# A change to a kernel

A Trainium2 kernel in Tile. Each change is traced through the code before it is run; then its result is given, and at the end why.

## The inputs

From the reference program:

~~~python
D_MODEL = 1024
BATCH = 1
SEQ = 256
DEPTH = 2
DEC_BATCH = 8
DEC_SEQ = 8
PAST_LEN = 2048
PAGE_SIZE = 128
GLA_HEADS = 4
GLA_DK = D_MODEL // 8
GLA_DV = D_MODEL // 4
GLA_GATE_RANK = 16
GLA_GATE_NORM = 16.0
GLA_CHUNK = 64
RWKV_HEAD = 64
RWKV_HEADS = D_MODEL // RWKV_HEAD
RWKV_WIDTH = RWKV_HEADS * RWKV_HEAD
RWKV_DECAY_LORA = 64
RWKV_A_LORA = 64
RWKV_G_LORA = 128
RWKV_GN_EPS = 64e-5
LRU_WIDTH = D_MODEL
LRU_BLOCKS = 8
LRU_BLOCK = LRU_WIDTH // LRU_BLOCKS
LRU_C = 8.0
CONV_W = 4
SSD_INNER = D_MODEL
SSD_HEADDIM = 64
SSD_HEADS = SSD_INNER // SSD_HEADDIM
SSD_GROUPS = 2
SSD_STATE = 128
SSD_CHUNK = 64
SSD_CONV_CH = SSD_INNER + 2 * SSD_GROUPS * SSD_STATE
D_FF = -(-8 * D_MODEL // (3 * 256)) * 256
NORM_EPS = 1e-6
GLA_COLS = 2 * GLA_HEADS * GLA_DK + 2 * GLA_HEADS * GLA_DV + GLA_GATE_RANK
RWKV_COLS = 3 * RWKV_WIDTH + RWKV_DECAY_LORA + RWKV_A_LORA + RWKV_G_LORA
IN0 = GLA_COLS + RWKV_COLS
MIX0 = GLA_HEADS * GLA_DV + RWKV_WIDTH
~~~

The reference program's inputs, by name, type and shape:

~~~text
x_prompt: float32 [1, 256, 1024]
x_sample: float32 [8, 8, 1024]
state_gla: float32 [8, 4, 128, 256]
state_rwkv: float32 [8, 16, 64, 64]
state_rwkv_shift: float32 [8, 3328]
state_lru: float32 [8, 1024]
state_lru_conv: float32 [8, 3, 1024]
state_ssd: float32 [8, 16, 64, 128]
state_ssd_conv: float32 [8, 3, 1536]
w_in0: float32 [1024, 6416]
gla_w_a2: float32 [16, 512]
gla_b_a: float32 [512]
gla_g_norm: float32 [256]
rwkv_mu: float32 [3328]
rwkv_w0: float32 [1024]
rwkv_w2: float32 [64, 1024]
rwkv_a0: float32 [1024]
rwkv_a2: float32 [64, 1024]
rwkv_g2: float32 [128, 1024]
rwkv_k_k: float32 [1024]
rwkv_k_a: float32 [1024]
rwkv_r_k: float32 [16, 64]
rwkv_ln_w: float32 [1024]
rwkv_ln_b: float32 [1024]
w_out0: float32 [2048, 1024]
w_in1: float32 [1024, 4624]
lru_conv_w: float32 [4, 1024]
lru_conv_b: float32 [1024]
lru_w_r: float32 [8, 128, 128]
lru_b_r: float32 [8, 128]
lru_w_i: float32 [8, 128, 128]
lru_b_i: float32 [8, 128]
lru_lambda: float32 [1024]
ssd_conv_w: float32 [4, 1536]
ssd_conv_b: float32 [1536]
ssd_dt_bias: float32 [16]
ssd_a_log: float32 [16]
ssd_d: float32 [16]
ssd_norm_w: float32 [1024]
w_out1: float32 [2048, 1024]
g_mix: float32 [2, 1024]
g_ffn: float32 [2, 1024]
w_ffn_gate: float32 [2, 1024, 2816]
w_ffn_up: float32 [2, 1024, 2816]
w_ffn_down: float32 [2, 2816, 1024]
g_final: float32 [1024]
~~~

## The kernel

This version passes the check below. Parts that the changes do not touch are left out, as marked.

~~~python
import math
from contextlib import ExitStack
import concourse.bass as bass
import concourse.tile as tile
from concourse import mybir
from concourse._compat import with_exitstack
from concourse.masks import make_identity
F32 = mybir.dt.float32
F32R = mybir.dt.float32r
I32 = mybir.dt.int32
AF = mybir.ActivationFunctionType
OP = mybir.AluOpType
AX = mybir.AxisListType
PSUM = bass.MemoryType.PSUM
P = 128
D = 1024
KD = 8
NP_ = 256
NS = 64
NT = 320
NB = 8
DFF = 2816
KF = DFF // P
R0 = 3088
GAMMA = math.exp(-0.5)
LNEXP = "natural_log_exp_and_others"
class Net:
    def __init__(self, ctx, tc, A, O):
        self.ctx, self.tc, self.nc, self.A, self.O = ctx, tc, tc.nc, A, O
        self.n = 0
        self.cst = ctx.enter_context(tc.tile_pool(name="cst", bufs=1))
        self.wp = ctx.enter_context(tc.tile_pool(name="wp", bufs=1))
        self.xp = ctx.enter_context(tc.tile_pool(name="xp", bufs=1))
        self.sp = ctx.enter_context(tc.tile_pool(name="sp", bufs=1))
        self.ps = ctx.enter_context(tc.tile_pool(name="ps", bufs=1, space=PSUM))
        self.dr = ctx.enter_context(tc.tile_pool(name="dr", bufs=1, space=bass.MemoryType.DRAM))
        self.NSP = 8
        self.dq = self.nc.sync
# ... lines 39 to 42 left out
    def t(self, pool, shape, tag, bufs=1, dt=F32):
        return pool.tile(list(shape), dt, name=self.nm(tag), tag=tag, bufs=bufs)
    def acc(self):
        return self.t(self.ps, [P, 512], "acc", self.NACC)
    def mx(self):
        return self.t(self.ps, [P, 512], "mx", self.NMX)
# ... lines 49 to 57 left out
    def act(self, out, in_, f, scale=1.0, bias=None):
        if bias is None:
            self.nc.scalar.activation(out, in_, f, scale=scale)
        else:
            self.nc.scalar.activation(out, in_, f, scale=scale, bias=bias)
    def tt(self, out, a, b, op, eng=None):
        (eng or self.nc.vector).tensor_tensor(out, a, b, op=op)
    def stt(self, out, a, s, b, op0, op1):
        self.nc.vector.scalar_tensor_tensor(out, a, s, b, op0=op0, op1=op1)
    def mm(self, out, l, r, start=True, stop=True):
        self.nc.tensor.matmul(out, l, r, start=start, stop=stop)
    def tr(self, out, in_):
        k = in_.shape[0]
        self.nc.tensor.transpose(out, in_, self.ident[:k, :k])
# ... lines 72 to 74 left out
    def consts(self):
        nc, c = self.nc, self.cst
        self.ident = self.t(c, [P, P], "ident")
        make_identity(nc, self.ident)
        self.one = self.t(c, [P, 1], "one")
        nc.gpsimd.memset(self.one, 1.0)
        self.ones = self.t(c, [P, P], "ones")
        nc.gpsimd.memset(self.ones, 1.0)
        self.eps = {}
        for v in (1e-6, 1e-5, 64e-5):
# ... lines 85 to 90 stand in the diff
        raw = self.t(pool, [rows, P], tag + "r")
        at, r = {}, 0
        for name, ap, n in specs:
            self.dq.dma_start(out=raw[r:r + n, :], in_=ap)
            at[name] = (r, n)
            r += n
        ps = self.mx()
        self.tr(ps[:, :rows], raw[:rows, :])
        col = self.t(pool, [P, rows], tag + "c")
        nc.vector.tensor_copy(col, ps[:, :rows])
        return {k: col[:, a:a + n] for k, (a, n) in at.items()}
    def split(self, src):
        s = self.t(self.sp, [P, 2, NT], "sp", self.NSP, F32R)
        self.act(s[:, 0, :], src, AF.Copy)
        self.tt(s[:, 1, :], src, s[:, 0, :].bitcast(F32), OP.subtract)
        return s
    def wload(self, w, r0, nk, c0, nc_):
        raw = self.t(self.wp, [P, 8, P], "wraw", 3)
        hi = self.t(self.wp, [P, 8, P], "whi", 2, F32R)
        lo = self.t(self.wp, [P, 8, P], "wlo", 2, F32R)
# ... lines 111 to 115 left out
    def lin(self, acc, w, r0, xs, c0, nc_=P, start=True, stop=True):
        n = len(xs)
        for k0 in range(0, n, 8):
            nk = min(8, n - k0)
            hi, lo = self.wload(w, r0 + k0 * P, nk, c0, nc_)
            for k in range(nk):
                x = xs[k0 + k]
                a = start and k0 + k == 0
                z = stop and k0 + k == n - 1
                o = acc[:nc_, :NT]
                self.mm(o, hi[:, k, :nc_], x[:, 0, :], a, False)
                self.mm(o, hi[:, k, :nc_], x[:, 1, :], False, False)
                self.mm(o, lo[:, k, :nc_], x[:, 0, :], False, z)
    def rstd(self, sq, n, eps, out):
        ps = self.mx()
        for i, s in enumerate(sq):
# ... lines 132 to 187 stand in the diff
                hid.append(z)
            for m in range(KD):
                ad = self.acc()
                self.lin(ad, wd, 0, hid, m * P)
                self.tt(self.x[:, m, :], self.x[:, m, :], ad[:, :NT], OP.add)
    def out_proj(self, w, chunks, xd=None):
        for i in range(0, len(chunks), 8):
            xs = [self.split(c) for _, c in chunks[i:i + 8]]
# ... lines 196 to 203 left out
    def final(self, g):
        nc, O = self.nc, self.O
        with self.tc.tile_pool(name="fin", bufs=1) as p:
            ssum = self.t(p, [P, NT], "nsum", 1)
            for c in range(KD):
                if c == 0:
                    self.act(ssum, self.x[:, c, :], AF.Square)
                else:
                    sq = self.t(p, [P, NT], "nsq", 2)
# ... lines 213 to 234 left out
    def masks0(self, pool):
# ... lines 236 to 251 left out
        bo = self.t(pool, [P, P], "bones")
        nc.gpsimd.memset(bo, 0.0)
        for b in (0, 64):
            nc.gpsimd.memset(bo[b:b + 64, b:b + 64], 1.0)
        self.bones = bo
        self.eye = self.t(pool, [P, 32, 8], "eye")
        e1 = self.t(self.sp, [P, 640], "sp", self.NSP)[:, :256].rearrange("p (s c) -> p s c", c=8)
        for d, e in enumerate((self.eye, e1)):
            nc.gpsimd.memset(e, 0.0)
            for r in range(0, P, 32):
                x = e[r:r + 32]
                self.sel(x, [[1, 32], [-1, 8]], -16 * (r // 64) - 8 * d, 0, 1.0, OP.not_equal)
                self.sel(x, [[0, 32], [0, 8]], -16 if d else 15, 1 if d else -1)
        self.tt(self.eye, self.eye, e1, OP.add, nc.gpsimd)
        self.rst = self.t(pool, [P, NT], "rst")
        nc.gpsimd.memset(self.rst, 1.0)
        nc.gpsimd.memset(self.rst[:, 0:NP_:64], 0.0)
# ... lines 269 to 285 stand in the diff
                sp.append((n, A['rwkv_' + n].rearrange("(n p) -> n p", p=P), 8))
# ... lines 287 to 293 stand in the diff
            self.omu = self.t(p, [P, 26], "omu")
            nc.vector.tensor_scalar(self.omu, p0['mu'], -1.0, 1.0, op0=OP.mult, op1=OP.add)
            self.hw0, self.ha0, self.hka, self.oka = (self.t(p, [P, 8], n) for n in ("hw0", "ha0", "hka", "oka"))
# ... lines 297 to 325 stand in the diff
            self.lora, self.sgl = lora, sg
            mix, gla = [], []
            parts = getattr(self, 'parts', 'rwkv gla out')
            G = self.gla_front(h, W)
            q = self.rwkv_front(0, h, W)
            for i in range(4):
                mix += self.rwkv_back(q)
                if i < 3:
                    q = self.rwkv_front(i + 1, h, W)
                gla += self.gla_head(i, G, h, W)
            self.shift_out()
            if hasattr(self, 'dbg'):
                for i, t in enumerate(gla):
                    nc.sync.dma_start(out=self.dbg[i * P:(i + 1) * P, :], in_=t)
                for i, t in enumerate(mix):
                    nc.sync.dma_start(out=self.dbg[1024 + i * P:1024 + (i + 1) * P, :], in_=t)
# ... lines 342 to 362 stand in the diff
        return self.t(self.m0, [P, 512], "b2", 5)
    def rwkv_front(self, quarter, h, W):
        q = type("Quarter", (), {})()
        q.n = quarter
        t = lambda tag, w, n=1: self.t(self.m0, [P, 2, w], tag, n)
        q.AR = t("AR", 640).rearrange("p m (c a t) -> p m c a t", c=5, a=2)
        q.BKt = t("BKt", 640).rearrange("p m (c k) -> p m c k", c=5)
        q.SV = t("SV", 640).rearrange("p m (c k) -> p m c k", c=5)
        q.G = t("G", 640).rearrange("p m (c h t) -> p m c h t", c=5, h=2)
        q.GA = self.t(self.m0, [P, 64, 32], "GA", 1)
        q.GS = self.t(self.m0, [P, 2, 2, 64], "GS", 1)
# ... lines 374 to 387 stand in the diff
            self.nc.vector.tensor_scalar(kn[:, i, :], z[:, :NT], 1e-24, None, op0=OP.max)
        self.act(kn, kn, AF.Ln)
        self.act(kn, kn, AF.Exp, -0.5)
        for i in range(2):
            self.rwkv_pair(q, quarter * 2 + i, i, h, W, kr[i], kn[:, i, :])
# ... lines 393 to 397 left out
        return self.rwkv_norm(q)
    def rwkv_pair(self, q, m, i, h, W, kr, kn):
# ... lines 400 to 426 stand in the diff
        IW, Wp = cu, sg
        nc.vector.tensor_copy(q.wc[:, i, 0:4], Wt[:, 63:NP_:64])
# ... lines 429 to 445 stand in the diff
        self.stt(r, r, col('r_k'), kr, OP.mult, OP.mult)
        z = self.mx()
        self.mm(z[:, :NT], self.bones, r)
        self.tt(q.bv[:, i, :], z[:, :NT], v, OP.mult)
        for lo, n in ((0, 4), (4, 1)):
            z = self.mx()
            for c in range(lo, lo + n):
                self.tr(z[:, (c - lo) * P:(c - lo + 1) * P], BK[:, c, :, :].rearrange("p a t -> p (a t)"))
# ... lines 454 to 458 left out
        for lo, n in ((0, 4), (4, 1)):
# ... lines 460 to 494 left out
    def rwkv_inverse_s(self, q):
# ... lines 496 to 499 left out
        us, U, X, xr, T = (t[:64, 0:32], t[:32, 64:128], t[:32, 128:192], t[:, 192:208], t[:32, 256:320])
        nc.vector.tensor_reduce(us.rearrange("p (g t) -> p g t", t=8),
                                q.GS[0:64].rearrange("p m h (b t) -> p (m h) t b", t=8), axis=AX.X, op=OP.add)
        self.dq.dma_start(out=usd.rearrange("m h s t -> s (m h) t"), in_=us.rearrange("p (g t) -> p g t", t=8))
        self.dq.dma_start(out=U, in_=usd.rearrange("m h (b s) t -> (m h b) (s t)", s=8))
        v = lambda x: x.rearrange("p (s t) -> p s t", t=8)
        self.solve(v(U), v(X), T, 8)
        self.dq.dma_start(out=xsd.rearrange("m h (b s) t -> (m h b) (s t)", s=8), in_=X)
# ... lines 508 to 515 left out
    def rwkv_inverse(self, q):
        nc = self.nc
        U = self.t(self.m0, [P, 32, 32], "U", 1)
        X = self.t(self.m0, [P, 32, 8], "X", 1)
        T = self.t(self.m0, [P, 256], "T", 1)
# ... lines 521 to 532 left out
        XT = U.rearrange("p t s -> p (t s)")[:, :256].rearrange("p (t g) -> p t g", g=32)
        nc.vector.transpose(XT, X.rearrange("p s t -> p t s"))
        q.Tt = Tt = self.t(self.m0, [P, 2, 4, 64], "Tt", 1)
        for a in range(2):
            for b in range(2):
                src = XT[a * 64 + b * 32:a * 64 + b * 32 + 32].rearrange("p t (b g h) -> p h g b t", b=2, h=2)
# ... lines 539 to 582 left out
    def rwkv_prompt(self, q):
        nc = self.nc
        S = None
        for c in range(4):
# ... lines 587 to 606 left out
            if c:
                tmp = self.t(self.m0, [P, 2, 64], "rw", 2)
# ... lines 609 to 618 left out
        self.dq.dma_start(out=self.O[3][0, q.n * 4:q.n * 4 + 4].rearrange("h v k -> v h k"),
                            in_=o.rearrange("v (h k) -> v h k", k=64))
    def rwkv_sample(self, q):
        nc, A, O = self.nc, self.A, self.O
# ... lines 623 to 682 left out
    def rwkv_norm(self, q):
        nc, p0 = self.nc, self.p0
        yc, sq = (self.t(self.m0, [P, 2, NT], "fn", 2) for _ in range(2))
# ... lines 686 to 697 left out
        for i in range(2):
# ... lines 699 to 703 left out
            wg = self.t(self.m0, [P, P], "wg", 1)
# ... lines 705 to 726 left out
    def stack(self, src, first):
        t = self.g1_(F32R)
        v = t[:, :256].rearrange("p (b a t) -> p b a t", b=NB, a=4)
        hi, lo = (v[:, :, 0::2], v[:, :, 1::2]) if first else (v[:, :, 0:2], v[:, :, 2:4])
# ... lines 731 to 733 left out
        for a in range(2):
            self.tt(lo[:, :, a], s, hi[:, :, 0].bitcast(F32), OP.subtract)
        return t
    def g1_(self, dt=F32):
        return self.t(self.m0, [P, NT], "gg", self.NG1, dt)
    def gla_front(self, h, W):
        nc, A, O, p0 = self.nc, self.A, self.O, self.p0
        self.masks_gla(self.l0)
        hgn = self.t(self.l0, [P, 2], "hgn")
# ... lines 743 to 751 stand in the diff
            z = self.mx()
            ba = p0['b_a'][:, i:i + 1]
            self.mm(z[:, :NT], a2[:, i * P:(i + 1) * P], al)
# ... lines 755 to 762 left out
    def gla_head(self, i, G, h, W):
        nc, A, O = self.nc, self.A, self.O
        b, hgn = G
        b = b[:, i]
        E1, E2, E3 = self.g1_(), self.g1_(), self.g1_()
        self.act(E1, b, AF.Exp, 1.0 / 16)
        self.act(E2, b, AF.Exp, -1.0 / 16)
        for lo, hi, n, l in ((0, NP_, 4, 64), (NP_, NT, NB, 8)):
            x = b[:, lo:hi].rearrange("p (c t) -> p c t", t=l)
            self.tt(E3[:, lo:hi].rearrange("p (c t) -> p c t", t=l), x[:, :, l - 1:l].to_broadcast([P, n, l]), x,
# ... lines 773 to 785 stand in the diff
        self.mm(z[:64, NP_:NT], kd[:, NP_:NT], qd[:, NP_:NT])
        PT = self.PT[i % 2]
        nc.vector.copy_predicated(PT[:, :NP_], self.mkg[:, :NP_], z[:, :NP_])
# ... lines 789 to 798 stand in the diff
        kt = self.t(self.m0, [P, 256], "gkt", 1).rearrange("p (g k) -> p g k", g=2)
        z = self.mx()
        y = self.mx()
        for j in range(2):
            for g in range(2):
                self.tr(z[:, g * 256 + j * P:g * 256 + j * P + P], v[j][:, g * P:(g + 1) * P])
            self.tr(y[:64, j * P:(j + 1) * P], v[j][:, NP_:NT])
        self.act(vt, z.rearrange("p (g v) -> p g v", g=2), AF.Copy)
# ... lines 807 to 834 left out
        self.dq.dma_start(out=O[2][0, i], in_=S[4])
# ... lines 836 to 846 left out
        for b4 in range(4):
            S0 = self.t(self.m0, [P, 2, 256], "S0", 3)
            self.dq.dma_start(out=S0, in_=sd[b4, i])
            for g in range(2):
                c0 = NP_ + (g * 4 + b4) * 8
# ... lines 852 to 862 left out
        for j in range(2):
            self.act(o[j], Z[j][:, :NT], AF.Copy)
        sq = [self.g1_(), self.g1_()]
        for j in range(2):
            self.act(sq[j], o[j], AF.Square)
        self.tt(sq[0], sq[0], sq[1], OP.add, nc.gpsimd)
        r = sq[1]
        self.rstd([sq[0]], 256, 1e-5, r)
        res = []
# ... lines 872 to 882 stand in the diff
    def softplus(self, pool, out, u):
        nc = self.nc
        r, n = u.shape
# ... lines 886 to 925 left out
    def g1(self, dt=F32):
        return self.t(self.m1, [P, NT], "g1", self.NG1, dt)
    NG1, NS4 = 14, 13
    def s4(self):
        return self.t(self.m1, [P, 1024], "s4", self.NS4)
    def conv(self, acc, ch, n, w, b, pad, out):
        nc = self.nc
# ... lines 933 to 977 stand in the diff
            self.masks1(p)
            self.hbr, self.hbi, self.hnw = (self.t(p, [P, 8], n) for n in ("hbr", "hbi", "hnw"))
            for dst, n in ((self.hbr, 'br'), (self.hbi, 'bi'), (self.hnw, 'nw')):
                nc.vector.tensor_scalar(dst, p1[n], 0.5, None, op0=OP.mult)
            nl, pl = self.t(p, [P, 8], "nl"), self.t(p, [P, 8], "pl")
            with tc.tile_pool(name="spl", bufs=1) as q:
                nc.vector.tensor_scalar(nl, p1['lam'], -1.0, None, op0=OP.mult)
# ... lines 985 to 988 left out
            v16 = self.t(p, [16, 2], "v16")
            for i, n in enumerate(('ssd_dt_bias', 'ssd_a_log')):
                self.dq.dma_start(out=v16[:, i:i + 1], in_=A[n].rearrange("(h a) -> h a", a=1))
            self.act(v16[:, 1:2], v16[:, 1:2], AF.Exp)
            nc.vector.tensor_scalar(v16[:, 1:2], v16[:, 1:2], -1.0, None, op0=OP.mult)
            self.v16 = v16
            self.dcol = self.t(p, [P, 8], "dcol")
            for hh in range(2):
                self.dq.dma_start(out=self.dcol[hh * 64:hh * 64 + 64],
                                    in_=A['ssd_d'].rearrange("(m a) -> a m", a=2)[hh].partition_broadcast(64))
# ... lines 999 to 1015 stand in the diff
                s = self.ssd_front(h, W)
            if 'lru' in parts:
                lru = [self.lru_front(n, h, W) for n in range(8)]
                self.lru_out()
            if 'ssd' in parts:
                ssd = self.ssd_back(s, h, W)
# ... lines 1022 to 1024 left out
            if hasattr(self, 'dbg'):
                for i, t in enumerate(lru):
                    nc.sync.dma_start(out=self.dbg[i * P:(i + 1) * P, :], in_=t)
                for i, t in enumerate(ssd):
                    nc.sync.dma_start(out=self.dbg[1024 + i * P:1024 + (i + 1) * P, :], in_=t)
            if 'out' in parts:
                self.out_proj(A['w_out1'], [(0, c) for c in lru] + [(1024, c) for c in ssd])
# ... lines 1032 to 1039 stand in the diff
        for nm_, b in (('lru_w_r', self.hbr), ('lru_w_i', self.hbi)):
            w = self.t(self.m1, [P, P], "lrw", 2)
            self.dq.dma_start(out=w, in_=A[nm_][n])
            z = self.mx()
            self.mm(z[:, :NT], w, xc)
            t = self.g1()
            self.act(t, z[:, :NT], AF.Tanh, 0.5, col(b))
            th.append(t)
        r, i = th
        av, e = self.g1(), self.g1()
        self.act(av, r, AF.Exp, col(self.nl), col(self.nl))
        self.act(r, r, AF.Tanh, col(self.pl), col(self.pl))
        self.act(e, av, AF.Square)
        self.stt(e, e, 1.0, r, OP.add, OP.mult)
        self.act(e, e, AF.Sqrt)
# ... lines 1055 to 1061 stand in the diff
        nc.vector.tensor_tensor_scan(hs, av, i, 0.0, op0=OP.mult, op1=OP.add)
# ... lines 1063 to 1071 stand in the diff
        self.act(s, s, AF.Tanh, 0.044715 * math.sqrt(2.0 / math.pi))
# ... lines 1073 to 1086 stand in the diff
        pl = self.m1
# ... lines 1088 to 1096 stand in the diff
        nc.vector.tensor_tensor_scan(cs, self.rs16, u, 0.0, op0=OP.mult, op1=OP.add)
        nc.vector.tensor_copy(R[32:48], cs)
        cl = u
        for lo, hi, n, l in ((0, NP_, 4, 64), (NP_, NT, NB, 8)):
            x = cs[:, lo:hi].rearrange("p (c t) -> p c t", t=l)
            self.tt(cl[:, lo:hi].rearrange("p (c t) -> p c t", t=l), x[:, :, l - 1:l].to_broadcast([16, n, l]), x,
                    OP.subtract)
# ... lines 1104 to 1110 left out
        self.dq.dma_start(out=csd.rearrange("c h t -> h c t"), in_=cs.rearrange("h (c t) -> h c t", t=64))
        self.dq.dma_start(out=ecd, in_=ec)
        self.dq.dma_start(out=dwd, in_=dw)
# ... lines 1114 to 1119 left out
        self.dq.dma_start(out=q.Ls.rearrange("p h t -> p (h t)"),
                            in_=csd[4].rearrange("h t -> (h t)").partition_broadcast(64))
# ... lines 1122 to 1127 left out
        ps = self.mx()
# ... lines 1129 to 1133 left out
        ps = self.mx()
# ... lines 1135 to 1137 left out
        self.act(dec, ps[:, :64].rearrange("p (c h) -> p c h", c=4), AF.Exp)
        for x, tk, r in ((q.L[0], TK[:, 0, 32:48], P), (q.L[1], TK[:, 1, 32:48], P), (q.Ls, TK[:64, 2, 32:48], 64)):
            self.tt(x, x, tk.unsqueeze(2).to_broadcast([r, 16, 64]), OP.subtract)
# ... lines 1141 to 1148 stand in the diff
            self.act(t, y, AF.Tanh, 0.5)
            o = self.t(pool, [P, NT], tag, bufs)
            self.stt(t, t, 1.0, y, OP.add, OP.mult)
            self.act(o, t, AF.Copy, 0.5)
# ... lines 1153 to 1222 left out
        for hf in range(2):
# ... lines 1224 to 1228 left out
        self.dq.dma_start(out=O[7][0].rearrange("(m a) e s -> (a e) m s", a=2), in_=o)
        return q
    def stack1(self, s, first):
        t = self.g1(F32R)
        v = t[:, :256].rearrange("p (b a t) -> p b a t", b=NB, a=4)
        hi, lo = (v[:, :, 0::2], v[:, :, 1::2]) if first else (v[:, :, 0:2], v[:, :, 2:4])
# ... lines 1235 to 1240 left out
    def ssd_back(self, q, h, W):
        out = []
        for gr in range(2):
            ys, ss = [], None
            for m in range(gr * 4, gr * 4 + 4):
                y = self.ssd_pair(q, m, h, W)
                ys.append(y)
                sq = self.g1()
# ... lines 1249 to 1259 left out
    def ssd_pair(self, q, m, h, W):
        nc, A, O = self.nc, self.A, self.O
        gr = m // 4
        N = self.s4().rearrange("p (b s) -> p b s", b=NB)
        self.dq.dma_start(out=N, in_=A['state_ssd'][:, 2 * m:2 * m + 2].rearrange("b a e s -> (a e) b s"))
        T = self.s4().rearrange("p (b s) -> p b s", b=NB)
        for hf in range(2):
# ... lines 1267 to 1270 left out
        I = self.mx()
# ... lines 1272 to 1274 left out
        for b in range(NB):
            c0 = NP_ + b * 8
# ... lines 1277 to 1300 left out
        st = self.g1(F32R)
        self.act(st[:, :256], z[:, :256], AF.Copy)
        for g in range(2):
            z = self.mx()
            self.mm(z, st[:, g * P:(g + 1) * P], q.Bx[gr][:, g].rearrange("p b s -> p (b s)"))
            for b4 in range(4):
                b = g * 4 + b4
# ... lines 1308 to 1328 stand in the diff
    n.ffn(1, g['f1'])
    n.final(g['fin'])
_INS = ['x_prompt', 'x_sample', 'state_gla', 'state_rwkv', 'state_rwkv_shift', 'state_lru', 'state_lru_conv',
        'state_ssd', 'state_ssd_conv', 'w_in0', 'gla_w_a2', 'gla_b_a', 'gla_g_norm', 'rwkv_mu', 'rwkv_w0',
        'rwkv_w2', 'rwkv_a0', 'rwkv_a2', 'rwkv_g2', 'rwkv_k_k', 'rwkv_k_a', 'rwkv_r_k', 'rwkv_ln_w', 'rwkv_ln_b',
        'w_out0', 'w_in1', 'lru_conv_w', 'lru_conv_b', 'lru_w_r', 'lru_b_r', 'lru_w_i', 'lru_b_i', 'lru_lambda',
        'ssd_conv_w', 'ssd_conv_b', 'ssd_dt_bias', 'ssd_a_log', 'ssd_d', 'ssd_norm_w', 'w_out1', 'g_mix', 'g_ffn',
# ... lines 1336 to 1339 left out
def kernel(**inputs):
# ... lines 1341 to 1344 left out
    arrays, A, O = {}, {}, []
    for name in _INS:
        a = _np.ascontiguousarray(inputs[name])
        arrays[f"in_{name}_dram"] = a
        A[name] = nc.dram_tensor(f"in_{name}_dram", a.shape, mybir.dt.from_np(a.dtype), kind="ExternalInput").ap()
    for i, shape in enumerate(_OUTS):
        O.append(nc.dram_tensor(f"out_{i}_dram", shape, F32, kind="ExternalOutput").ap())
# ... lines 1352 to 1355 left out
~~~

## The check

Each version is built for the chip and then run in the instruction-level simulator with its race detector on. The run must end, and the outputs must be finite and agree with the reference within bounds. A version can fail by a data race, a semaphore race, a deadlock, NaN or inf, wrong values, a read of memory that it has not written, or a refusal by the build. The simulator fills memory that was never written with NaN and refuses most reads of bytes that still belong to an earlier tile. Tile gives a tile its slot at its first write; tiles of one tag take their slots in the order in which the code first writes them, while other ready work may be reordered; a deadlock over slots is found when the kernel is built.

## Change 1, to the kernel above

~~~diff
--- before.py
+++ after.py
@@ -85,6 +85,27 @@
             e = self.t(c, [P, 1], f"eps{len(self.eps)}")
             nc.gpsimd.memset(e, v)
             self.eps[v] = e
+    def rows_in(self, out, rows):
+        ps = self.mx()
+        n = rows.shape[0]
+        for r0 in range(0, n, P):
+            k = min(P, n - r0)
+            s = self.t(self.cst, [P, P], "rows", 3)
+            self.dq.dma_start(out=s[:k], in_=rows[r0:r0 + k])
+            self.tr(ps[:, r0:r0 + k], s[:k])
+        self.nc.vector.tensor_copy(out, ps[:, :n])
+    def rows_out(self, cols, *dst):
+        n = cols.shape[1]
+        for r0 in range(0, n, P):
+            k = min(P, n - r0)
+            ps = self.mx()
+            self.tr(ps[:k, :P], cols[:, r0:r0 + k])
+            s = self.t(self.cst, [P, P], "rows", 3)
+            self.nc.vector.tensor_copy(s[:k], ps[:k, :P])
+            for c0, rows in dst:
+                lo, hi = max(r0, c0), min(r0 + k, c0 + rows.shape[0])
+                if lo < hi:
+                    self.dq.dma_start(out=rows[lo - c0:hi - c0], in_=s[lo - r0:hi - r0])
     def params(self, pool, tag, specs):
         nc = self.nc
         rows = sum(s[2] for s in specs)
@@ -132,56 +153,75 @@
             self.mm(ps[:, :NT], self.ones, s, i == 0, i == len(sq) - 1)
         self.act(out, ps[:, :NT], AF.Ln, 1.0 / n, self.eps[eps])
         self.act(out, out, AF.Exp, -0.5)
-    def norm(self, pool, x, g):
+    def norm(self, tmp, x, g, room, first):
         nc = self.nc
-        ssum = self.t(pool, [P, NT], "nsum", 1)
+        h = type("Normed", (), {})()
+        h.raw, h.first, h.tmp = [], first, tmp
+        ssum = tmp()
         for c in range(KD):
+            s = room()
+            self.act(s[:, 0, :], x[:, c, :], AF.Copy, g[:, c:c + 1])
+            self.stt(s[:, 1, :], x[:, c, :], g[:, c:c + 1], s[:, 0, :].bitcast(F32), OP.mult, OP.subtract)
+            h.raw.append(s)
             if c == 0:
                 self.act(ssum, x[:, c, :], AF.Square)
             else:
-                sq = self.t(pool, [P, NT], "nsq", 2)
+                sq = tmp()
                 self.act(sq, x[:, c, :], AF.Square)
                 if c < KD - 1:
                     self.tt(ssum, ssum, sq, OP.add, nc.gpsimd)
-        r = self.t(pool, [P, NT], "nr", 1)
-        self.rstd([ssum, sq], D, 1e-6, r)
-        out = []
+        h.r = tmp()
+        self.rstd([ssum, sq], D, 1e-6, h.r)
+        h.x = []
         for c in range(KD):
-            h = self.t(pool, [P, NT], "nh", 2)
-            self.stt(h, x[:, c, :], g[:, c:c + 1], r, OP.mult, OP.mult)
-            out.append(self.split(h))
-        return out
+            t = tmp()
+            self.stt(t, x[:, c, :], g[:, c:c + 1], h.r, OP.mult, OP.mult)
+            h.x.append(self.split(t))
+        return h
+    def proj(self, h, w, c0, n=P):
+        a = self.acc()
+        if h.first == 0:
+            self.lin(a, w, 0, h.x, c0, n)
+            return a[:n, :NT]
+        h.first -= 1
+        self.lin(a, w, 0, h.raw, c0, n)
+        t = h.tmp()[:n]
+        self.tt(t, a[:n, :NT], h.r[:n], OP.mult)
+        return t
     def new_x(self):
         return self.t(self.xp, [P, KD, NT], "x")
-    def load_x(self):
+    def load_x(self, pool):
         nc, A = self.nc, self.A
         self.x = self.new_x()
-        with self.tc.tile_pool(name="xin", bufs=1) as p:
-            raws = []
+        raws = []
+        for hf in range(2):
             for g, (src, n) in enumerate(((A['x_prompt'][0, 0:128, :], 128), (A['x_prompt'][0, 128:256, :], 128),
                                           (A['x_sample'].rearrange("b t d -> (b t) d"), 64))):
-                r = self.t(p, [P, D], f"xin{g}")
-                nc.sync.dma_start(out=r[:n, :], in_=src)
+                r = self.t(pool, [P, 512], f"xin{g}", 2)
+                nc.sync.dma_start(out=r[:n, :], in_=src[:, hf * 512:hf * 512 + 512])
                 raws.append((r, n))
-            for c in range(KD):
-                ps = self.acc()
-                for g, (r, n) in enumerate(raws):
-                    self.tr(ps[:, g * P:g * P + n], r[:n, c * P:(c + 1) * P])
-                nc.vector.tensor_copy(self.x[:, c, :], ps[:, :NT])
+        return raws
+    def turn_x(self, raws):
+        for c in range(KD):
+            ps = self.acc()
+            for g in range(3):
+                r, n = raws[c // 4 * 3 + g]
+                self.tr(ps[:, g * P:g * P + n], r[:n, c % 4 * P:(c % 4 + 1) * P])
+            self.nc.vector.tensor_copy(self.x[:, c, :], ps[:, :NT])
     def ffn(self, layer, g):
         nc, A = self.nc, self.A
         wg, wu, wd = (A[n][layer] for n in ('w_ffn_gate', 'w_ffn_up', 'w_ffn_down'))
         with self.tc.tile_pool(name=f"ffn{layer}", bufs=1) as p:
-            h = self.norm(p, self.x, g)
+            h = self.norm(lambda: self.t(p, [P, NT], "ft", 8), self.x, g,
+                          lambda: self.t(p, [P, 2, NT], "fr", 8, F32R), 4)
             hid = []
             for m in range(KF):
-                ag, au = self.acc(), self.acc()
-                self.lin(ag, wg, 0, h, m * P)
-                self.lin(au, wu, 0, h, m * P)
+                ag = self.proj(h, wg, m * P)
+                au = self.proj(h, wu, m * P)
                 s = self.t(p, [P, NT], "fs", 2)
-                self.act(s, ag[:, :NT], AF.Silu)
+                self.act(s, ag, AF.Silu)
                 y = self.t(p, [P, NT], "fy", 2)
-                self.tt(y, s, au[:, :NT], OP.mult)
+                self.tt(y, s, au, OP.mult)
                 z = self.t(p, [P, 2, NT], "fz", KF, F32R)
                 self.act(z[:, 0, :], y, AF.Copy)
                 self.tt(z[:, 1, :], y, z[:, 0, :].bitcast(F32), OP.subtract)
@@ -269,17 +309,23 @@
         nc.gpsimd.memset(self.rst[:, NP_::8], 0.0)
     def mix_shift(self, acc, ch, dst):
         mu = self.p0['mu'][:, ch:ch + 1]
-        self.act(dst, acc[:, :NT], AF.Copy, self.omu[:, ch:ch + 1])
+        self.act(dst, acc, AF.Copy, self.omu[:, ch:ch + 1])
         self.stt(dst[:, 1:NP_], acc[:, 0:NP_ - 1], mu, dst[:, 1:NP_], OP.mult, OP.add)
         d3 = dst[:, NP_:NT].rearrange("p (b t) -> p b t", t=8)
         a3 = acc[:, NP_:NT].rearrange("p (b t) -> p b t", t=8)
         self.stt(d3[:, :, 1:], a3[:, :, :7], mu, d3[:, :, 1:], OP.mult, OP.add)
-        self.stt(d3[:, :, 0], self.shT[:, ch, :], mu, d3[:, :, 0], OP.mult, OP.add)
+        self.stt(d3[:, :, 0], self.shT[:, :, ch], mu, d3[:, :, 0], OP.mult, OP.add)
         self.nc.vector.tensor_copy(self.shg[:, :, ch], acc[:, 255:NT:8])
     def layer0(self):
         nc, A, O, tc = self.nc, self.A, self.O, self.tc
         with ExitStack() as cx:
             self.l0 = p = cx.enter_context(tc.tile_pool(name="l0", bufs=1))
+            self.m0 = cx.enter_context(tc.tile_pool(name="m0", bufs=1))
+            room = []
+            for n in ("AR", "BKt", "SV", "G"):
+                t = self.t(self.m0, [P, 4, NT], n, 1, F32R)
+                room += [t[:, 0:2], t[:, 2:4]]
+            h = self.norm(self.g1_, self.x, self.g['m0'], lambda: room.pop(0), 2)
             f = lambda n, k: (n, A[n].rearrange("(n p) -> n p", p=P), k)
             sp = [('mu', A['rwkv_mu'].rearrange("(n p) -> n p", p=P), 26)]
             for n in ('w0', 'a0', 'k_k', 'k_a', 'ln_w', 'ln_b'):
@@ -287,7 +333,6 @@
             sp.append(('r_k', A['rwkv_r_k'].rearrange("(n a) k -> n (a k)", a=2), 8))
             sp.append(('b_a', A['gla_b_a'].rearrange("(n p) -> n p", p=P), 4))
             sp.append(('g_n', A['gla_g_norm'].rearrange("(n p) -> n p", p=P), 2))
-            sp.append(('g', A['g_mix'][0].rearrange("(n p) -> n p", p=P), 8))
             self.p0 = self.params(p, "p0", sp)
             self.masks0(p)
             p0 = self.p0
@@ -297,29 +342,18 @@
             for dst, n in ((self.hw0, 'w0'), (self.ha0, 'a0'), (self.hka, 'k_a')):
                 nc.vector.tensor_scalar(dst, p0[n], 0.5, None, op0=OP.mult)
             nc.vector.tensor_scalar(self.oka, p0['k_a'], -0.5, 1.0, op0=OP.mult, op1=OP.add)
-            self.shT = self.t(p, [P, 26, 8], "shT")
+            self.shT = self.t(p, [P, 8, 26], "shT")
+            self.rows_in(self.shT.rearrange("p b c -> p (b c)"), A['state_rwkv_shift'].rearrange("b (c p) -> (b c) p", p=P))
             self.shg = self.t(p, [P, 9, 26], "shg")
-            with tc.tile_pool(name="shl", bufs=1) as q:
-                s = self.t(q, [8, 26 * P], "shl")
-                self.dq.dma_start(out=s, in_=A['state_rwkv_shift'])
-                ps = self.mx()
-                for ch in range(26):
-                    self.tr(ps[:, ch * 8:ch * 8 + 8], s[:, ch * P:(ch + 1) * P])
-                nc.vector.tensor_copy(self.shT.rearrange("p a b -> p (a b)"), ps[:, :208])
-            with tc.tile_pool(name="n0", bufs=1) as q:
-                h = self.norm(q, self.x, p0['g'])
             xd = self.t(self.dr, [P, KD, NT], "xd")
             nc.sync.dma_start(out=xd, in_=self.x)
             self.bv = self.new_x()
             W = A['w_in0']
             C0 = R0 + 3072
-            self.m0 = cx.enter_context(tc.tile_pool(name="m0", bufs=1))
             lora = self.t(p, [P, NT], "lora")
             sg = self.t(p, [P, NT], "sgl")
             for i, dst in enumerate((lora, sg)):
-                a = self.acc()
-                self.lin(a, W, 0, h, C0 + i * P)
-                self.mix_shift(a, 24 + i, dst)
+                self.mix_shift(self.proj(h, W, C0 + i * P), 24 + i, dst)
             self.act(lora[0:64], lora[0:64], AF.Tanh)
             self.act(sg, sg, AF.Tanh, 0.5)
             nc.vector.tensor_scalar(sg, sg, 0.5, 0.5, op0=OP.mult, op1=OP.add)
@@ -342,21 +376,11 @@
             if 'out' in parts:
                 self.out_proj(A['w_out0'], [(1024, c) for c in mix] + [(0, c) for c in gla], xd)
     def shift_out(self):
-        nc, O = self.nc, self.O
-        s = self.shg.rearrange("p j c -> p (j c)")
-        ps = self.mx()
-        st = self.vp()[:104].rearrange("p (a b) -> p a b", a=3)
-        for i, (lo, n) in enumerate(((26, 104), (130, 104), (0, 26))):
-            self.tr(ps[:n, i * P:(i + 1) * P], s[:, lo:lo + n])
-        nc.vector.tensor_copy(st[:, 0:2, :], ps[:104, 0:256].rearrange("p (a b) -> p a b", a=2))
-        nc.vector.tensor_copy(st[:26, 2, :], ps[:26, 256:384])
-        dst = O[11].rearrange("b (c p) -> (b c) p", p=P)
-        self.dq.dma_start(out=dst[0:104], in_=st[:, 0, :])
-        self.dq.dma_start(out=dst[104:208], in_=st[:, 1, :])
-        self.dq.dma_start(out=O[4].rearrange("b (c p) -> (b c) p", p=P), in_=st[:26, 2, :])
-    NF1, NG1 = 11, 11
-    def f1(self):
-        return self.t(self.m0, [P, NT], "f1", self.NF1)
+        v = lambda o: o.rearrange("b (c p) -> (b c) p", p=P)
+        self.rows_out(self.shg.rearrange("p j c -> p (j c)"), (0, v(self.O[4])), (26, v(self.O[11])))
+    NG1 = 11
+    def f1(self, role, bufs=1):
+        return self.t(self.m0, [P, NT], role, bufs)
     def vp(self):
         return self.t(self.m0, [P, 384], "vp", 2)
     def b2(self):
@@ -374,14 +398,12 @@
         q.BV = t("BV", 320).rearrange("p m (c v) -> p m c v", c=5)
         q.bv = self.bv[:, 2 * quarter:2 * quarter + 2]
         q.wc = t("wc", 12)
-        kr = [self.f1(), self.f1()]
+        kr = [self.f1("kr", 2), self.f1("kr", 2)]
         kn = t("kn", 320)
         for i in range(2):
             m = quarter * 2 + i
-            a = self.acc()
-            self.lin(a, W, 0, h, R0 + (8 + m) * P)
-            self.mix_shift(a, 8 + m, kr[i])
-            sq = self.f1()
+            self.mix_shift(self.proj(h, W, R0 + (8 + m) * P), 8 + m, kr[i])
+            sq = self.f1("kk")
             self.act(sq, kr[i], AF.Square, self.p0['k_k'][:, m:m + 1])
             z = self.mx()
             self.mm(z[:, :NT], self.bones, sq)
@@ -400,27 +422,25 @@
         nc, p0 = self.nc, self.p0
         col = lambda n: p0[n][:, m:m + 1]
         c5 = lambda ap: ap.rearrange("p (c t) -> p c t", t=64)
-        r = self.f1()
+        r = self.f1("r", 2)
         vp = self.vp()
         nc.gpsimd.memset(vp[:, 0:64], 0.0)
         v = vp[:, 64:384]
         for dst, ch in ((r, m), (v, 16 + m)):
-            a = self.acc()
-            self.lin(a, W, 0, h, R0 + ch * P)
-            self.mix_shift(a, ch, dst)
+            self.mix_shift(self.proj(h, W, R0 + ch * P), ch, dst)
         cs = slice(m * P, (m + 1) * P)
         wa = self.t(self.m0, [P, P], "wl", 2)
         self.dq.dma_start(out=wa[0:64], in_=self.A['rwkv_w2'][:, cs])
         self.dq.dma_start(out=wa[64:128], in_=self.A['rwkv_a2'][:, cs])
         z = self.mx()
         self.mm(z[:, :NT], wa[0:64], self.lora[0:64])
-        sg = self.f1()
+        sg = self.f1("sg", 2)
         self.act(sg, z[:, :NT], AF.Tanh, 0.5, self.hw0[:, m:m + 1])
         nc.vector.tensor_scalar(sg, sg, 0.5, 0.5, op0=OP.mult, op1=OP.add)
-        cu = self.f1()
+        cu = self.f1("cu", 2)
         nc.vector.tensor_tensor_scan(cu, self.rst, sg, 0.0, op0=OP.mult, op1=OP.add)
         self.tt(sg, cu, sg, OP.subtract, nc.gpsimd)
-        Wt = self.f1()
+        Wt = self.f1("Wt")
         self.act(Wt, cu, AF.Exp, -GAMMA)
         self.act(cu, cu, AF.Exp, GAMMA)
         self.act(sg, sg, AF.Exp, -GAMMA)
@@ -429,17 +449,16 @@
         nc.vector.tensor_copy(q.wc[:, i, 4:12], Wt[:, NP_ + 7:NT:8])
         z = self.mx()
         self.mm(z[:, :NT], wa[64:128], self.lora[64:128])
-        a = self.f1()
+        a = self.f1("a")
         self.act(a, z[:, :NT], AF.Tanh, 0.5, self.ha0[:, m:m + 1])
-        kk = self.f1()
+        kk = self.f1("kk")
         self.stt(kk, kr, col('k_k'), kn, OP.mult, OP.mult)
-        f = self.f1()
-        self.act(f, a, AF.Identity, self.hka[:, m:m + 1], self.oka[:, m:m + 1])
-        self.tt(kr, kr, f, OP.mult)
         BK = self.t(self.m0, [P, 640], "BK", 2).rearrange("p (c a t) -> p c a t", c=5, a=2)
         self.tt(q.AR[:, i, :, 0, :], c5(kk), c5(Wp), OP.mult)
         self.tt(q.AR[:, i, :, 1, :], c5(r), c5(Wt), OP.mult)
         self.stt(kk, a, 1.0, kk, OP.add, OP.mult)
+        self.act(a, a, AF.Identity, self.hka[:, m:m + 1], self.oka[:, m:m + 1])
+        self.tt(kr, kr, a, OP.mult)
         self.stt(kk, kk, 0.5, IW, OP.mult, OP.mult)
         nc.gpsimd.tensor_copy(BK[:, :, 0, :], c5(kk))
         self.tt(BK[:, :, 1, :], c5(kr), c5(IW), OP.mult)
@@ -743,9 +762,7 @@
         nc.vector.tensor_scalar(hgn, p0['g_n'], 0.5, None, op0=OP.mult)
         a2, al = self.t(self.l0, [16, 512], "ga2"), self.t(self.l0, [16, NT], "gal")
         self.dq.dma_start(out=a2, in_=A['gla_w_a2'])
-        a = self.acc()
-        self.lin(a, W, 0, h, 2048, 16)
-        self.act(al, a[:16, :NT], AF.Copy)
+        self.act(al, self.proj(h, W, 2048, 16), AF.Copy)
         b = self.t(self.m0, [P, 4, NT], "gb")
         M = [self.g1_() for _ in range(4)]
         for i in range(4):
@@ -773,13 +790,11 @@
                     OP.subtract, nc.gpsimd)
         self.act(E3, E3, AF.Exp, 1.0 / 16)
         qd, kd, kc = self.g1_(), self.g1_(), self.g1_()
-        a = self.acc()
-        self.lin(a, W, 0, h, i * P)
-        self.stt(qd, a[:, :NT], P ** -0.5, E1, OP.mult, OP.mult)
-        a = self.acc()
-        self.lin(a, W, 0, h, 512 + i * P)
-        self.tt(kd, a[:, :NT], E2, OP.mult)
-        self.tt(kc, a[:, :NT], E3, OP.mult)
+        a = self.proj(h, W, i * P)
+        self.stt(qd, a, P ** -0.5, E1, OP.mult, OP.mult)
+        a = self.proj(h, W, 512 + i * P)
+        self.tt(kd, a, E2, OP.mult)
+        self.tt(kc, a, E3, OP.mult)
         z = self.mx()
         for g in range(2):
             self.mm(z[:, g * P:(g + 1) * P], kd[:, g * P:(g + 1) * P], qd[:, g * P:(g + 1) * P])
@@ -789,10 +804,8 @@
         nc.vector.copy_predicated(PT[:64, NP_:NT], self.mkg[:64, NP_:NT], z[:64, NP_:NT])
         v = []
         for j in range(2):
-            a = self.acc()
-            self.lin(a, W, 0, h, 1024 + i * 256 + j * P)
             t = self.g1_()
-            self.act(t, a[:, :NT], AF.Copy)
+            self.act(t, self.proj(h, W, 1024 + i * 256 + j * P), AF.Copy)
             v.append(t)
         vt = self.t(self.m0, [P, 512], "gvt", 1).rearrange("p (g v) -> p g v", g=2)
         vs = self.g1_()[:, :256]
@@ -872,11 +885,10 @@
         for j in range(2):
             t = o[j]
             self.stt(t, t, hgn[:, j:j + 1], r, OP.mult, OP.mult)
-            a = self.acc()
-            self.lin(a, W, 0, h, 2064 + i * 256 + j * P)
+            a = self.proj(h, W, 2064 + i * 256 + j * P)
             th = self.g1_()
-            self.act(th, a[:, :NT], AF.Tanh, 0.5)
-            self.stt(th, th, 1.0, a[:, :NT], OP.add, OP.mult)
+            self.act(th, a, AF.Tanh, 0.5)
+            self.stt(th, th, 1.0, a, OP.add, OP.mult)
             self.tt(t, t, th, OP.mult)
             res.append(t)
         return res
@@ -933,45 +945,37 @@
         tap = lambda j: w[:, j * n + ch:j * n + ch + 1]
         self.act(pad[:, ch, 0:8, 3:11], acc[:, NP_:NT].rearrange("p (b t) -> p b t", t=8), AF.Copy)
         nc.vector.tensor_copy(pad[:, ch, 8, 8:11], acc[:, NP_ - 3:NP_])
-        self.act(out, acc[:, :NT], AF.Identity, tap(3), b[:, ch:ch + 1])
+        self.act(out, acc, AF.Identity, tap(3), b[:, ch:ch + 1])
         o3 = out[:, NP_:NT].rearrange("p (b t) -> p b t", t=8)
         for j in range(1, 4):
             self.stt(out[:, j:NP_], acc[:, 0:NP_ - j], tap(3 - j), out[:, j:NP_], OP.mult, OP.add)
             self.stt(o3, pad[:, ch, 0:8, 3 - j:11 - j], tap(3 - j), o3, OP.mult, OP.add)
     def pad_in(self, state, n, tag):
-        nc = self.nc
         pad = self.t(self.l1, [P, n, 9, 11], tag)
-        with self.tc.tile_pool(name=tag + "l", bufs=1) as q:
-            s = self.t(q, [24, n * P], tag + "l")
-            self.dq.dma_start(out=s, in_=state.rearrange("b j c -> (b j) c"))
-            ps = self.mx()
-            for ch in range(n):
-                self.tr(ps[:, ch * 24:ch * 24 + 24], s[:, ch * P:(ch + 1) * P])
-            nc.vector.tensor_copy(pad[:, :, 0:8, 0:3], ps[:, :n * 24].rearrange("p (c b j) -> p c b j", c=n, j=3))
+        st = self.t(self.l1, [P, 24 * n], tag + "s")
+        self.rows_in(st, state.rearrange("b j (c p) -> (b j c) p", p=P))
+        self.nc.gpsimd.tensor_copy(pad[:, :, 0:8, 0:3], st.rearrange("p (b j c) -> p c b j", j=3, c=n))
         return pad
     def pad_out(self, pad, n, prompt, sample, tag):
-        nc = self.nc
-        for c0 in range(0, n, 4):
-            o = self.t(self.l1, [27, 512], "pdq", 2)
-            ps = self.mx()
-            t = self.t(self.l1, [P, 4, 27], "pdo", 2)
-            nc.vector.tensor_copy(t.rearrange("p c (b j) -> p c b j", j=3), pad[:, c0:c0 + 4, :, 8:11])
-            for c in range(4):
-                self.tr(ps[:27, c * P:(c + 1) * P], t[:, c, :])
-            self.act(o, ps[:27, :], AF.Copy)
-            cs = slice(c0 * P, (c0 + 4) * P)
-            self.dq.dma_start(out=sample.rearrange("b j c -> (b j) c")[:, cs], in_=o[:24, :])
-            self.dq.dma_start(out=prompt.rearrange("b j c -> (b j) c")[:, cs], in_=o[24:27, :])
+        st = self.t(self.l1, [P, 27 * n], tag)
+        v = st.rearrange("p (b j c) -> p b j c", j=3, c=n)
+        self.nc.gpsimd.tensor_copy(v, pad[:, :, :, 8:11].rearrange("p c b j -> p b j c"))
+        r = lambda o: o.rearrange("b j (c p) -> (b j c) p", p=P)
+        self.rows_out(st, (0, r(sample)), (24 * n, r(prompt)))
     def layer1(self):
         nc, A, O, tc = self.nc, self.A, self.O, self.tc
         with ExitStack() as cx:
             self.l1 = p = cx.enter_context(tc.tile_pool(name="l1", bufs=1))
+            self.m1 = cx.enter_context(tc.tile_pool(name="m1", bufs=1))
+            room = []
+            for _ in range(8):
+                room.append(self.t(self.m1, [P, 1024], "s4", self.NS4, F32R)[:, :640].rearrange("p (a t) -> p a t", a=2))
+            h = self.norm(self.g1, self.x, self.g['m1'], lambda: room.pop(0), 2)
             rows = lambda n: A[n].rearrange("(n p) -> n p", p=P)
             flat = lambda n: A[n].rearrange("a (n p) -> (a n) p", p=P)
             p1 = self.params(p, "p1", [('lw', flat('lru_conv_w'), 32), ('lb', rows('lru_conv_b'), 8),
                                        ('br', A['lru_b_r'], 8), ('bi', A['lru_b_i'], 8),
-                                       ('lam', rows('lru_lambda'), 8),
-                                       ('g', A['g_mix'][1].rearrange("(n p) -> n p", p=P), 8)])
+                                       ('lam', rows('lru_lambda'), 8)])
             p1.update(self.params(p, "p2", [('sw', flat('ssd_conv_w'), 48), ('sb', rows('ssd_conv_b'), 12),
                                             ('nw', rows('ssd_norm_w'), 8)]))
             self.p1 = p1
@@ -999,17 +1003,8 @@
             self.lpad = self.pad_in(A['state_lru_conv'], 8, "lpad")
             self.spad = self.pad_in(A['state_ssd_conv'], 12, "spad")
             self.lsT, self.lsg = self.t(p, [P, 8, 8], "lsT"), self.t(p, [P, 9, 8], "lsg")
-            with tc.tile_pool(name="lsl", bufs=1) as q:
-                s = self.t(q, [8, D], "lsl")
-                self.dq.dma_start(out=s, in_=A['state_lru'])
-                ps = self.mx()
-                for n in range(8):
-                    self.tr(ps[:, n * 8:n * 8 + 8], s[:, n * P:(n + 1) * P])
-                nc.vector.tensor_copy(self.lsT.rearrange("p a b -> p (a b)"), ps[:, :64])
-            with tc.tile_pool(name="n1", bufs=1) as q:
-                h = self.norm(q, self.x, p1['g'])
+            self.rows_in(self.lsT.rearrange("p b n -> p (b n)"), A['state_lru'].rearrange("b (n p) -> (b n) p", p=P))
             W = A['w_in1']
-            self.m1 = cx.enter_context(tc.tile_pool(name="m1", bufs=1))
             parts = getattr(self, 'parts', 'ssd lru out')
             ssd, lru = [], []
             if 'ssd' in parts:
@@ -1032,8 +1027,7 @@
     def lru_front(self, n, h, W):
         nc, A, p1 = self.nc, self.A, self.p1
         col = lambda t: t[:, n:n + 1]
-        a = self.acc()
-        self.lin(a, W, 0, h, 1024 + n * P)
+        a = self.proj(h, W, 1024 + n * P)
         xc = self.g1()
         self.conv(a, n, 8, p1['lw'], p1['lb'], self.lpad, xc)
         th = []
@@ -1055,7 +1049,7 @@
         self.stt(i, i, 1.0, xc, OP.add, OP.mult)
         self.stt(i, i, 0.5, e, OP.mult, OP.mult)
         t8 = self.t(self.m1, [P, 8], "t8", 2)
-        self.tt(t8, av[:, NP_::8], self.lsT[:, n, :], OP.mult)
+        self.tt(t8, av[:, NP_::8], self.lsT[:, :, n], OP.mult)
         self.tt(i[:, NP_::8], i[:, NP_::8], t8, OP.add)
         nc.vector.memset(av[:, NP_::8], 0.0)
         hs = self.t(self.l1, [P, NT], "mo", 8)
@@ -1063,9 +1057,8 @@
         nc.vector.tensor_copy(self.lsg[:, :, n], hs[:, 255:NT:8])
         return hs
     def lru_gate(self, n, hs, h, W):
-        a = self.acc()
-        self.lin(a, W, 0, h, n * P)
-        x = a[:, :NT]
+        a = self.proj(h, W, n * P)
+        x = a
         s = self.g1()
         self.act(s, x, AF.Square)
         self.stt(s, s, 1.0 / 0.044715, x, OP.add, OP.mult)
@@ -1073,14 +1066,10 @@
         self.stt(s, s, 1.0, x, OP.add, OP.mult)
         self.stt(hs, s, 0.5, hs, OP.mult, OP.mult)
     def lru_out(self):
-        nc, O = self.nc, self.O
+        O = self.O
         self.pad_out(self.lpad, 8, O[6], O[13], "lpo")
-        ps = self.mx()
-        self.tr(ps[:72, :P], self.lsg.rearrange("p j n -> p (j n)"))
-        o = self.t(self.l1, [72, P], "lso")
-        self.act(o, ps[:72, :P], AF.Copy)
-        self.dq.dma_start(out=O[5].rearrange("b (n p) -> (b n) p", p=P), in_=o[0:8])
-        self.dq.dma_start(out=O[12].rearrange("b (n p) -> (b n) p", p=P), in_=o[8:72])
+        v = lambda o: o.rearrange("b (n p) -> (b n) p", p=P)
+        self.rows_out(self.lsg.rearrange("p j n -> p (j n)"), (0, v(O[5])), (8, v(O[12])))
     def ssd_front(self, h, W):
         nc, A, O, p1 = self.nc, self.A, self.O, self.p1
         q = type("Ssd", (), {})()
@@ -1088,9 +1077,8 @@
         R = self.t(pl, [96, NT], "R3")
         nc.gpsimd.memset(R, 0.0)
         u = self.g1()[:16]
-        a = self.acc()
-        self.lin(a, W, 0, h, 4608, 16)
-        self.act(u, a[:16, :NT], AF.Identity, 1.0, self.v16[:, 0:1])
+        a = self.proj(h, W, 4608, 16)
+        self.act(u, a, AF.Identity, 1.0, self.v16[:, 0:1])
         self.softplus(lambda r, n: self.g1()[:r, :n], R[0:16], u)
         nc.vector.tensor_scalar(u, R[0:16], self.v16[:, 1:2], None, op0=OP.mult)
         cs = self.g1()[:16]
@@ -1141,8 +1129,7 @@
             nc.vector.tensor_scalar(x, x, 0.0, None, op0=OP.min)
             self.act(x, x, AF.Exp)
         def silu(ch, pool, tag, bufs):
-            a = self.acc()
-            self.lin(a, W, 0, h, 3072 + ch * P)
+            a = self.proj(h, W, 3072 + ch * P)
             y = self.g1()
             self.conv(a, ch, 12, p1['sw'], p1['sb'], self.spad, y)
             t = self.g1()
@@ -1308,21 +1295,24 @@
                 e = NP_ + 8 * b + 7
                 self.stt(N[:, b, :], N[:, b, :], q.CE[:, m, e:e + 1], z[:, b4 * P:(b4 + 1) * P], OP.mult, OP.add)
         self.dq.dma_start(out=O[14][:, 2 * m:2 * m + 2].rearrange("b a e s -> (a e) b s"), in_=N)
-        a = self.acc()
-        self.lin(a, W, 0, h, 2048 + m * P)
+        a = self.proj(h, W, 2048 + m * P)
         th = self.g1()
-        self.act(th, a[:, :NT], AF.Tanh, 0.5)
-        self.stt(th, th, 1.0, a[:, :NT], OP.add, OP.mult)
+        self.act(th, a, AF.Tanh, 0.5)
+        self.stt(th, th, 1.0, a, OP.add, OP.mult)
         self.tt(y, y, th, OP.mult)
         return y
 @with_exitstack
 def body(ctx, tc, A, O):
     n = Net(ctx, tc, A, O)
-    n.consts()
-    g = n.params(n.cst, "pg", [('f0', A['g_ffn'][0].rearrange("(n p) -> n p", p=P), 8),
-                               ('f1', A['g_ffn'][1].rearrange("(n p) -> n p", p=P), 8),
-                               ('fin', A['g_final'].rearrange("(n p) -> n p", p=P), 8)])
-    n.load_x()
+    vec = lambda t: t.rearrange("(n p) -> n p", p=P)
+    with tc.tile_pool(name="xin", bufs=1) as p:
+        raws = n.load_x(p)
+        n.consts()
+        g = n.params(n.cst, "pg", [('m0', vec(A['g_mix'][0]), 8), ('m1', vec(A['g_mix'][1]), 8),
+                                   ('f0', vec(A['g_ffn'][0]), 8), ('f1', vec(A['g_ffn'][1]), 8),
+                                   ('fin', vec(A['g_final']), 8)])
+        n.g = g
+        n.turn_x(raws)
     n.layer0()
     n.ffn(0, g['f0'])
     n.layer1()
~~~

### Trace

1. Hunks in order.
   - `rows_in`/`rows_out`: new; tag "rows" (3 x 512 B in `cst`) and "mx" PSUM tiles.
   - `norm`: takes `tmp`, `room`, `first`; makes eight raw pairs in `room`, temporaries from `tmp`, eight `split` tiles of tag "sp". `proj`: new, uses `raw` and `h.r` for the first few calls.
   - `load_x`/`turn_x`: halves of 512 columns, tags "xin0..2", bufs 2.
   - `ffn`: tags "ft" 8 and "fr" 8.
   - `mix_shift`: `shT` index becomes `[:, :, ch]`.
   - `layer0`: `m0` opened early, raw pairs in tags AR, BKt, SV, G; `norm` moved to the top, ahead of `params` and `masks0`.
   - `shift_out`, `f1`: rows through `rows_out`; one tag "f1" becomes role tags.
   - `rwkv_front`, `rwkv_pair`, GLA: `proj` for `lin`; `f` folded into `a`.
   - `pad_in`, `pad_out`, `layer1`, LRU, SSD: row transposes, raw pairs in "s4", `norm` first, `lsT` re-indexed.
   - `body`: `xin` pool around the constants; gains moved to "pg".

2. `rows_in`: for the shift state n = 8*26 = 208, so trips are r0 = 0, k = 128 and r0 = 128, k = 80; the DMA writes `s[:k]` and `tr` reads `s[:k]` with a k by k identity. For the SSD pad n = 288: trips 128, 128, 32. All lie within 512 fp32 columns of one bank. Column b*26+c matches `shT` as [P, 8, 26], and `self.shT[:, :, ch]` gives eight values over b. `lsT` follows the same layout with c of 8.

3. `rows_out`: for `shg`, n = 9*26 = 234, trips k = 128 and 106. `dst` splits at 26: first trip rows 0..26 to O[4] and 26..128 to O[11]; second trip `rows[102:208]` from `s[0:106]`. For `lsg`, n = 72: rows 0..8 and 8..72. For the SSD pad, 324 columns: last trip k = 68, with prompt rows starting at 288. Indices agree. The evacuation is on VectorE, legal for PSUM.

4. `load_x` and `turn_x`: raws has six entries, and c = 0 picks 0..2, c = 4 picks 3..5, c = 7 picks 3..5 at columns 384..512. Each tag has two buffers, so both halves live together. `consts` writes `ident` before `turn_x` reads it. The 64-row third block writes columns 256..320. Closed.

5. `norm` temporaries in `ffn`, tag "ft", 8 slots: `ssum` and seven `sq` fill eight; `h.r` is the ninth. The early `sq` tiles are freed by the gpsimd adds, which need nothing later, so `h.r` gets a slot. `t` tiles then free as each `split` reads them. While `first` counts 4 to 0, `h.r` stays held and seven slots remain. No cycle. In `layer0` the tag "gg" has 11 slots and the same walk applies; `h.r` is last read by the second `proj` (`sg`), before GLA.

6. Is scale by `h.r` after the product valid? `raw` holds x*g split into hi and lo; the column factor r is per token and identical on every partition, because `self.ones` sums over partitions. Multiplying the output column gives the same product. `h.r[:n]` for n = 16 reads rows 0..16. Closed.

7. The raw room in `layer0`: four tiles of 4*320 = 1280 elements, equal to the 2*640 of AR, BKt, SV, G. Their last readers are the two LoRA projections, and those precede `rwkv_front`; the later tile waits for release. No cycle by itself.

8. `f1` roles: "kk" has one buffer and is used as `sq` then as `kk`; `sq` is read by one Square/matmul step and freed. `Wt` and `a` have one buffer each, freed inside a pair. `a` is overwritten by Identity only after `self.stt(kk, a, 1.0, kk, ...)`, and Tile tracks that write after read.

9. Tag "sp": who holds its slots when `masks0` runs? `self.NSP = 8`, and `norm` ends with `h.x.append(self.split(t))` for eight c, each a tile of tag "sp". All eight are held by `h.x`. Formerly `masks0(p)` came before `norm`; now `h = self.norm(...)` stands ahead of `self.masks0(p)`.

10. `masks0` has, untouched, `e1 = self.t(self.sp, [P, 640], "sp", self.NSP)`, first written by `nc.gpsimd.memset(e, 0.0)` on the second trip of the `enumerate` loop. First writes of one tag keep code order, so slots 1..8 go to the splits and `e1` is the ninth. It needs one split released.

11. When is a split released? After its last reader. `h.x` is read by every `proj` once `first` is 0: all of `rwkv_front(0..3)`, `gla_front` and `gla_head(0..3)`, the last being `2064 + i * 256 + j * P` with i = 3, j = 1. Each such `lin` reads all eight `x`, so no split is freed early.

12. Can all those readers run without `e1`? `self.tt(self.eye, self.eye, e1, ...)` makes `eye` depend on `e1`. The eye's reader is in lines left out; its shape [P, 32, 8] and its name fit the right side of the triangular solve in `rwkv_inverse`, whose X is [P, 32, 8]. Quarter 1's `rwkv_front` writes AR, BKt, SV, G with one buffer each, so it needs quarter 0's `rwkv_back` to have finished reading them. If that back end needs the inverse, quarter 1's v and r projections wait on it, with only a few tiles of slack before quarter 3. So `e1` waits for the splits, the splits for quarter 3's projections, those for quarter 0's solve, and the solve for `eye`, hence `e1`. The cycle closes.

13. Could reordering open it? Other ready work may move, but the readers in quarters 1 to 3 are held by single-buffer tags, and tag order forbids `e1` from going ahead of the splits. Nothing printed raises `NSP`; lines 39 to 42 are unseen.

14. Remaining: the layer 1 raws take 8 of 13 "s4" slots and are freed after two projections; `masks1` is not printed. Space: "f1" stays at eleven tiles in all, and `ffn` grows while the layer pools are closed.

15. Weighing: shapes, layouts and the arithmetic of the late normalisation hold. The one cycle is over tag "sp" and does not depend on timing; it would be found when the kernel is built. Its unseen links include the reader of `eye`. The forecast is a deadlock over slots.

Verdict before the run: it deadlocks (chance of passing: 6 in 100).

### Result

The version deadlocked.

~~~text
DeadlockException: Deadlock detected!
Tile sp_63_284 (needed by I-302, InstMemset from kernel.py::300) is waiting for a slot of tag 'sp' of pool 'sp' (bufs=8); all of that tag's slots are held by sp_40_210, sp_42_215, sp_44_220, sp_46_225, sp_48_230, sp_50_235, sp_52_240, sp_54_245.
Tile wg_265_1366 (needed by I-1367, InstDMACopy from kernel.py::724) is waiting for a slot of tag 'wg' of pool 'm0' (bufs=1); all of that tag's slots are held by wg_263_1359.
Tile S0_403_2056 (needed by I-2057, InstDMACopy from kernel.py::862) is waiting for a slot of tag 'S0' of pool 'm0' (bufs=3); all of that tag's slots are held by S0_397_2020, S0_399_2032, S0_401_2044.
Tile x_1030_5409 (needed by I-5410, InstDMACopy from kernel.py::238) is waiting for a slot of tag 'x' of pool 'xp' (bufs=1); all of that tag's slots are held by x_76_346.
Tile vp_517_2682 (needed by I-2683, InstMemset from kernel.py::427) is waiting for a slot of tag 'vp' of pool 'm0' (bufs=2); all of that tag's slots are held by vp_290_1466, vp_319_1631.
Tile wl_555_2921 (needed by I-2922, InstDMACopy from kernel.py::433) is waiting for a slot of tag 'wl' of pool 'm0' (bufs=2); all of that tag's slots are held by wl_328_1705, wl_526_2756.
Tile kk_335_1726 (needed by I-1727, InstTensorScalarPtr from kernel.py::66) is waiting for a slot of tag 'kk' of pool 'm0' (bufs=1); all of that tag's slots are held by kk_306_1561.
Tile wc_273_1377 (needed by I-1555, InstTensorCopy from kernel.py::448) is waiting for a slot of tag 'wc' of pool 'm0' (bufs=1); all of that tag's slots are held by wc_117_517.
Tile AR_266_1370 (needed by I-1564, InstTensorTensor from kernel.py::64) is waiting for a slot of tag 'AR' of pool 'm0' (bufs=1); all of that tag's slots are held by AR_110_510.
Tile acc_510_2638 (needed by I-2645, InstMatmult from kernel.py::68) is waiting for a slot of tag 'acc' of pool 'ps' (bufs=3); all of that tag's slots are held by acc_408_2080, acc_413_2116, acc_504_2597.
[cut]
~~~

## Trying a fix

Steps 9 to 13 of the trace found this: `sp_63_284`, needed by the memset I-302, is `e1`, and `sp_40_210` to `sp_54_245` are the eight splits in `h.x` that fill `bufs=8`. The `AR`, `wc` and `vp` waits fit step 12's chain; the message is cut.

~~~diff
--- before.py
+++ after.py
@@ -296,5 +296,5 @@
         self.bones = bo
         self.eye = self.t(pool, [P, 32, 8], "eye")
-        e1 = self.t(self.sp, [P, 640], "sp", self.NSP)[:, :256].rearrange("p (s c) -> p s c", c=8)
+        e1 = self.g1_()[:, :256].rearrange("p (s c) -> p s c", c=8)
         for d, e in enumerate((self.eye, e1)):
             nc.gpsimd.memset(e, 0.0)
~~~

`e1` needs 256 of the 320 columns of a "gg" tile. That tag has 11 slots; after `norm` only `h.r` stays held, since each `t` is freed by its split. The add into `eye` then frees `e1`, so the cycle opens without extra space and `norm` stays first. `masks1`, unprinted and now also behind its `norm`, could hide the same slip, and later slot counts in layer 1 are untested; both weigh less than the cure. Chance of passing: 79 in 100.

The patched version passed the check.

The run confirms the cure: moving `e1` to tag "gg" opens the cycle. It was not run on a chip. `norm` still stands first; `e1` now waits in turn for a "gg" slot. Calling `masks0(p)` before `norm` looks possible too, but gives up that lead. Of "`AR`, `wc` and `vp` waits fit step 12's chain", `vp` does not fit: `vp_517_2682` belongs to quarter 2, while step 12 holds quarter 1's projections.

## Why change 1 failed

The rule is from the check: Tile gives a slot at first write, and tiles of one tag are first written in code order. A scratch tile that comes after long-lived tiles filling its tag therefore waits until one of them has had its last reader. If every one of them has a reader that needs what the scratch tile holds, the wait never ends.

In the kernel before the change `masks0(p)` ran before `norm`, so `e1` stood ahead of the splits in tag `sp`, and its slot could be released to them.

On a chip. The build stops while the instructions are being ordered, so no program exists and nothing reaches a chip.

The trace in hindsight. The forecast was right. The outcome stands, but two details prove false. Step 12 says that quarter 1's v and r projections wait on the solve, and step 13 that the readers in quarters 1 to 3 are held by single-buffer tags. In the message all three slots of `acc` are held by acc_408_2080 and later tiles, so the `acc` tiles of quarter 1's projections had been released and those projections had run. What waits is quarter 2: vp_517_2682 stands behind quarter 1's vp_290_1466 and vp_319_1631, in a tag of two buffers. The cycle still closes, because quarters 2 and 3 and `gla_head(3)` also read the splits. Steps 9 to 11 decided it.

Recounted: `rows_in` 128 and 80, `shg` 234 columns as 128 and 106, SSD pad 324 with a last trip of 68, the role tags of `f1` eleven in all, and "ft" eight before `h.r`.

Step 12 rested on a guess, the reader of `eye` in left-out lines; the message supports it, with AR_266_1370 behind AR_110_510, and so does the pass with only `e1` moved. The reader itself is not printed. Step 13 left open lines 39 to 42; the message's bufs=8 closes that for `NSP`. The doubt over `masks1` in step 14 is closed by the patched version, which changes nothing but `e1` and passes.

To carry over. When a change moves a long-lived producer earlier, list every later first write to the same pool tag, scratch tiles in untouched helpers included, and check that each can get its slot without waiting for a reader that itself needs what the new tile holds.
